# A change to a kernel

A Trainium2 kernel in Tile for eight cores. Each change is traced through the code before it is run; then its result is given, and at the end why.

## The inputs

From the reference program:

~~~python
D_MODEL = 1024
BATCH = 1
SEQ = 512
DEPTH = 1
CHUNK = 64
N_HEADS = 8
HEAD_DIM = 64
D_ATTN = N_HEADS * HEAD_DIM
LEFT_CHUNKS = 8
BAND = (LEFT_CHUNKS + 1) * CHUNK
REL_CLIP = 128
N_REL = 2 * REL_CLIP + 1
D_CONV = D_MODEL // 2
CONV_W = 31
N_BRANCH = 2
D_IN = 2 * D_CONV + 3 * D_ATTN + N_BRANCH * D_MODEL
PEER_HEADS = 8
PEER_NKEYS = 128
PEER_N = PEER_NKEYS * PEER_NKEYS
PEER_DQ = 256
PEER_DH = PEER_DQ // 2
PEER_TOPK = 16
PEER_BLOCK = 128
EPS = 1e-6
NEG_INF = -1e30
kernel_name = 'hybrid_conv_chunkattn_peer_adaln'
_drawn_inputs = setup_float32
def setup_float32(seed: int = 0) -> dict:
    key = jax.random.key(0)
    ks = jax.random.split(key, 24)
    f32 = jnp.float32
    def nrm(k, shape, scale):
        return jax.random.normal(k, shape, f32) * scale
    L, D = DEPTH, D_MODEL
    return {
        'x': nrm(ks[0], (BATCH, SEQ, D), 1.0),
        'c': nrm(ks[1], (BATCH, D), 1.0),
        'w_ada': nrm(ks[2], (L, D, 6 * D), 0.5 * D ** -0.5),
        'b_ada': nrm(ks[3], (L, 6 * D), 0.02),
        'norm1_g': 1.0 + nrm(ks[4], (L, D), 0.1),
        'norm2_g': 1.0 + nrm(ks[5], (L, D), 0.1),
        'w_in': nrm(ks[6], (L, D, D_IN), D ** -0.5),
        'conv_dw': nrm(ks[7], (L, CONV_W, D_CONV), CONV_W ** -0.5),
        'conv_b': nrm(ks[8], (L, D_CONV), 0.02),
        'conv_ln_g': 1.0 + nrm(ks[9], (L, D_CONV), 0.1),
        'conv_ln_b': nrm(ks[10], (L, D_CONV), 0.02),
        'w_conv_out': nrm(ks[11], (L, D_CONV, D), D_CONV ** -0.5),
        'q_norm_g': 1.0 + nrm(ks[12], (L, HEAD_DIM), 0.1),
        'k_norm_g': 1.0 + nrm(ks[13], (L, HEAD_DIM), 0.1),
        'rel_bias': nrm(ks[14], (L, N_HEADS, N_REL), 0.5),
        'w_attn_out': nrm(ks[15], (L, D_ATTN, D), D_ATTN ** -0.5),
        'w_out': nrm(ks[16], (L, D, D), D ** -0.5),
        'peer_wq': nrm(ks[17], (L, D, PEER_HEADS * PEER_DQ), D ** -0.5),
        'peer_keys': nrm(ks[18], (L, PEER_HEADS, 2, PEER_NKEYS, PEER_DH), PEER_DH ** -0.5),
        'peer_u': nrm(ks[19], (L, PEER_N, D), D ** -0.5),
        'peer_v': nrm(ks[20], (L, PEER_N, D), PEER_HEADS ** -0.5),
    }
def setup_float32(seed=0):
    import zlib
    import numpy as np
    out = dict(_drawn_inputs(seed))
    spreads = {}
    factors = {'b_ada': 4.096,
     'norm1_g': 4.14,
     'norm2_g': 2.697,
     'conv_b': 8.0,
     'conv_ln_g': 4.216,
     'conv_ln_b': 23.077,
     'q_norm_g': 8.0,
     'k_norm_g': 8.0,
     'rel_bias': 4.995}
    for name, (base, spread) in spreads.items():
        noise = np.random.default_rng([zlib.crc32(name.encode()), seed]).standard_normal(out[name].shape)
        drawn = base * np.exp(spread * noise) if base else spread * noise
        out[name] = __import__('jax').numpy.asarray(drawn.astype(out[name].dtype))
    for name, factor in factors.items():
        out[name] = (out[name] * factor).astype(out[name].dtype)
    return out
def setup_inputs():
    return {k: jnp.asarray(v).astype(jnp.bfloat16) for k, v in setup_float32(0).items()}
~~~

## The kernel

This version passes the check below. Parts that the changes do not touch are left out, as marked.

~~~python
from concourse import mybir
import concourse.bass as bass
from concourse.masks import make_identity
BF = mybir.dt.bfloat16
F32 = mybir.dt.float32
U32 = mybir.dt.uint32
ALU = mybir.AluOpType
AF = mybir.ActivationFunctionType
AX = mybir.AxisListType
EN = mybir.EngineType
GROUPS = [list(range(8))]
EPS = 1e-6
NEG = -3.0e38
def input_shard_spec():
    eight = ("core_a", "core_b", "hbm")
    return {
        "peer_u": (None, eight, None),
        "peer_v": (None, eight, None),
    }
def kernel(tc, ins, outs):
    nc = tc.nc
    V, S, T, P, Q = nc.vector, nc.scalar, nc.tensor, nc.gpsimd, nc.sync
    def exchange(dst, src, **kw):
        red = "reduce" in kw
        with tc.collective(replica_groups=GROUPS, shared_outs=[dst], shared_ins=[src] if red else [], sems=1) as cc:
            (r,) = cc.sems
            inc = cc.remote_dma_broadcast_einops(dst, src, remote_sem=r, **kw)
            cc.wait_inc(r, inc, acquire=[dst], acquire_for_writing=[src] if red else [])
    def exchanges(*parts):
        with tc.collective(replica_groups=GROUPS, shared_outs=[p[0] for p in parts], sems=len(parts)) as cc:
            incs = []
            for (dst, src, kw), r in zip(parts, cc.sems):
                incs.append((r, cc.remote_dma_broadcast_einops(dst, src, remote_sem=r, **kw), dst))
            for r, inc, dst in incs:
                cc.wait_inc(r, inc, acquire=[dst])
    x, w_in = ins["x"], ins["w_in"]
    with tc.sbuf_pool(name="const", bufs=1) as cst, tc.sbuf_pool(name="big", bufs=1) as big, \
            tc.psum_pool(name="ps", bufs=8) as psp, tc.tile_pool(name="dr", bufs=1, space=bass.MemoryType.DRAM) as drp, \
            tc.manual_schedule(engines={EN.PE, EN.Activation, EN.DVE, EN.SP, EN.Pool}):
        def bank(dt=F32):
            return psp.tile([128, 512] if dt == F32 else [128, 1024], dt, tag="b", name="b")
        wa = big.tile([128, 16384], BF, tag="r1", name="xa")
# ... lines 43 to 47 left out
        ust = big.tile([128, 16, 1024], BF, tag="r2", name="ust")
        wy = big.tile([128, 16, 1024], BF, tag="wv", name="wy")
        wco, wao, wot = wy[:, 0:4, :], wy[:, 4:8, :], wy[:, 8:16, :]
        wqh = cst.tile([128, 8, 256], BF, name="wqh")
        keyT = cst.tile([128, 2, 128], BF, name="keyT")
        fr = tc.sbuf_pool(name="front", bufs=1)
        frp = fr.__enter__()
        ccol = frp.tile([128, 8], BF, name="ccol")
        S.dma_start(out=ccol[:], in_=ins["c"][0, :].rearrange("(p b) -> p b", b=8))
        epst = cst.tile([128, 1], F32, name="epst")
        V.memset(epst[:], EPS)
        dmy = cst.tile([128, 1], F32, name="dmy")
        S.activation(out=dmy[:], in_=epst[:], func=AF.Tanh)
        S.dma_start(out=xt[:, 2, :], in_=x[0, 256:384, :])
        brows = frp.tile([56, 128], BF, name="brows")
        brows2 = frp.tile([16, 128], BF, name="brows2")
        rows_of = lambda n: ins[n][0, :].rearrange("(b p) -> b p", p=128)
        S.dma_start(out=brows[0:48, :], in_=rows_of("b_ada"))
        S.dma_start(out=brows[48:56, :], in_=rows_of("norm1_g"))
        ident = cst.tile([128, 128], BF, name="ident")
        make_identity(nc, ident[:])
        rb = frp.tile([1, 257], BF, name="rb")
        ppid = nc.gpsimd.partition_id()
        P.dma_start(out=rb[:], in_=ins["rel_bias"][0, bass.ds(ppid, 1), :])
        flip = cst.tile([128, 128], BF, name="flip")
        P.memset(flip[:], 0.0)
        P.affine_select(out=flip[:], in_=flip[:], compare_op=ALU.not_equal, fill=1.0, base=-127,
                        pattern=[[1, 128]], channel_multiplier=1)
        cw = frp.tile([16, 2, 64], BF, name="cw")
        P.memset(cw[:], 0.0)
        def load_x(t):
            Q.dma_start(out=xt[:, t, :], in_=x[0, 128 * t:128 * t + 128, :])
        def load_ada(h):
            w = 256 + 256 * h
            Q.dma_start(out=wad[h], in_=ins["w_ada"][0, :, bass.ds(pid * w + 2048 * h, w)].rearrange("(p b) n -> p b n", b=8))
# ... lines 83 to 87 left out
        Q.dma_start(out=cw[0:15, :, :], in_=ins["conv_dw"][0, 0:30, bass.ds(pid * 64, 64)].rearrange("(a b) c -> a b c", b=2))
        Q.dma_start(out=cw[15:16, 0, :], in_=ins["conv_dw"][0, 30:31, bass.ds(pid * 64, 64)])
        def wcol(dst, base, n):
            Q.dma_start(out=dst, in_=w_in[0, :, bass.ds(pid * n + base, n)].rearrange("(b p) n -> p b n", p=128))
        for j in range(2):
            wcol(wqkv[:, :, 64 * j:64 * j + 64], 1024 + 512 * j, 64)
        qkg = frp.tile([128, 2, 64], BF, name="qkg")
        for j, n in enumerate(("q_norm_g", "k_norm_g")):
            P.dma_start(out=qkg[:, j, :], in_=ins[n][0:1, :].to_broadcast([128, 64]))
        P.dma_start(out=brows2[0:8, :], in_=rows_of("norm2_g"))
        P.dma_start(out=brows2[8:12, :], in_=rows_of("conv_ln_g"))
        P.dma_start(out=brows2[12:16, :], in_=rows_of("conv_ln_b"))
        cbrow = frp.tile([1, 64], BF, name="cbrow")
        xoT = frp.tile([128, 8, 4, 16], F32, name="xoT")
        kst = frp.tile([128, 2, 128], BF, name="kst")
        def loads_a():
            for j in range(2):
                wcol(wab[:, :, 64 * j:64 * j + 64], 512 * j, 64)
            for j in range(2):
                wcol(wgt[:, :, 128 * j:128 * j + 128], 2560 + 1024 * j, 128)
            load_ada(1)
            Q.dma_start(out=fdr[:], in_=frow[:])
            Q.dma_start(out=cbrow[:], in_=ins["conv_b"][0:1, bass.ds(pid * 64, 64)])
            load_u(0)
            fap = fdr[:]
            Q.dma_start(out=mb[:], in_=bass.AP(fap.tensor, fap.offset, [[1, 128], [1, 512]]))
            Q.dma_start(out=wao, in_=ins["w_attn_out"][0].rearrange("(b p) n -> p b n", p=128))
        def load_wot(j, n):
            Q.dma_start(out=wot[:, j:j + n, :], in_=ins["w_out"][0, 128 * j:128 * (j + n), :].rearrange("(b p) n -> p b n", p=128))
        def load_u(i, n=4):
            Q.dma_start(out=ust[:, i:i + n, :],
                        in_=ins["peer_u"][0, 128 * i:128 * (i + n), :].rearrange("(i j) d -> j i d", j=128))
        def loads_b():
            load_wot(7, 1)
            load_u(4, 1)
            load_u(5, 1)
            load_u(6, 2)
            Q.dma_start(out=kst[:], in_=ins["peer_keys"][0, bass.ds(pid, 1)].rearrange("h z k d -> k (h z) d"))
            load_u(8, 1)
            load_u(9, 1)
            load_u(10, 2)
            load_u(12, 1)
            Q.dma_start(out=wqh[:], in_=ins["peer_wq"][0, :, bass.ds(pid * 256, 256)].rearrange("(b p) n -> p b n", p=128))
        identf = cst.tile([128, 128], F32, name="identf")
        V.tensor_copy(out=identf[:], in_=ident[:])
        onesf = cst.tile([128, 128], F32, name="onesf")
        V.memset(onesf[:], 1.0)
        onesb = cst.tile([128, 128], BF, name="onesb")
        V.memset(onesb[:], 1.0)
        meanb = cst.tile([128, 128], BF, name="meanb")
        V.memset(meanb[:], 1.0 / 1024)
        mhalf = cst.tile([128, 1], F32, name="mhalf")
        V.memset(mhalf[:], -0.5)
        cf = frp.tile([128, 3, 8], F32, name="cf")
        chl = frp.tile([128, 8, 2], BF, name="chl")
        S.activation(out=cf[:, 0, :], in_=ccol[:], func=AF.Tanh, scale=0.5)
        S.activation(out=dmy[:], in_=epst[:], func=AF.Sqrt)
        V.scalar_tensor_tensor(out=cf[:, 1, :], in0=cf[:, 0, :], scalar=1.0, in1=ccol[:], op0=ALU.add, op1=ALU.mult)
        V.tensor_scalar(out=cf[:, 2, :], in0=cf[:, 1, :], scalar1=0.5, scalar2=None, op0=ALU.mult)
        V.tensor_copy(out=chl[:, :, 0], in_=cf[:, 2, :])
        V.tensor_tensor(out=chl[:, :, 1], in0=cf[:, 2, :], in1=chl[:, :, 0], op=ALU.subtract)
        fdr = drp.tile([1, 640], BF, name="fdr")
        mb = frp.tile([128, 512], BF, name="mb")
        frow = frp.tile([1, 640], BF, name="frow")
        rc = frp.tile([128, 2], BF, name="rc")
        f1 = tc.sbuf_pool(name="f1", bufs=1)
        f1p = f1.__enter__()
        ss = frp.tile([128, 4], F32, name="ss")
        rs = frp.tile([128, 2, 4], F32, name="rs")
        rh = frp.tile([128, 4], BF, name="rh")
        junk = f1p.tile([128, 1024], BF, tag="rsb", name="junk")
        dg = f1p.tile([128, 8, 128], BF, tag="dg", name="dg")
        xT = ust[:, 8:12, :].rearrange("p i d -> p (i d)").rearrange("p (b l) -> p b l", b=8)
        def turn_x(t, copy):
            pt = bank(BF)
            for b in range(8):
                T.transpose(pt[:, 128 * b:128 * b + 128], xt[:, t, 128 * b:128 * b + 128], ident[:])
            copy(out=xT[:, :, 128 * t:128 * t + 128], in_=pt[:].rearrange("p (b l) -> p b l", b=8))
        def square(t):
            S.activation(out=junk[:], in_=xt[:, t, :], func=AF.Square, accum_out=ss[:, t:t + 1])
        def modcols(h, summed=True):
            n = 2 + 2 * h
            pm = bank()
            for k in range(n):
                for b in range(8):
                    T.matmul(pm[:, 2 * k:2 * k + 2], lhsT=wad[h][:, b, 128 * k:128 * k + 128], rhs=chl[:, b, :], start=b == 0, stop=b == 7)
            if not summed:
                return pm
            mc = frp.tile([128, n], F32, name="mc%d" % h)
            V.tensor_reduce(out=mc[:], in_=pm[:, 0:2 * n].rearrange("p (k z) -> p k z", z=2), axis=AX.X, op=ALU.add)
            return mc
        pdm = bank()
        def warm(n, w=512):
            for k in range(n):
                T.matmul(pdm[:, 0:w], lhsT=ident[:], rhs=xt[:, 0, 0:w], start=True, stop=True)
        square(0)
        square(2)
        V.scalar_tensor_tensor(out=wa[:, 2048:3072], in0=xt[:, 1, :], scalar=1.0, in1=xt[:, 1, :], op0=ALU.mult, op1=ALU.mult, accum_out=ss[:, 1:2])
# ... lines 186 to 191 left out
        modx = cst.tile([128, 8, 2], F32, name="modx")
        exchange(modx[:], mc[:], repeat="R p f -> S p R f")
        V.tensor_copy(out=wqkv[0:1, 0, 128:129], in_=mc[0:1, 0:1])
# ... lines 195 to 197 left out
        S.activation(out=rs[:, 0, :], in_=ss[:], func=AF.Sqrt, scale=1.0 / 1024, bias=epst[:])
        pt = bank(BF)
        T.transpose(pt[:, 0:56], brows[:], ident[0:56, 0:56])
        bc = cst.tile([128, 72], F32, name="bc")
        V.tensor_copy(out=bc[:, 0:56], in_=pt[:, 0:56])
        turn_x(3, S.copy)
        mod = cst.tile([128, 48], F32, name="mod")
        a1 = cst.tile([128, 8], F32, name="a1")
        V.tensor_tensor(out=mod[:, 0:16], in0=modx[:].rearrange("p r f -> p (r f)"), in1=bc[:, 0:16], op=ALU.add)
        V.scalar_tensor_tensor(out=a1[:], in0=mod[:, 8:16], scalar=1.0, in1=bc[:, 48:56], op0=ALU.add, op1=ALU.mult)
        for k in range(2):
            T.transpose(pt[:, 100 + 2 * k:101 + 2 * k], rb[:, 128 - 128 * k:256 - 128 * k], ident[0:1, 0:1])
        V.tensor_copy(out=rc[:], in_=pt[:, 100:104].rearrange("p (a b) -> p a b", b=2)[:, :, 0])
        T.transpose(pt[:, 64:80], brows2[:], ident[0:16, 0:16])
        pt0 = pt
        T.transpose(pt[:, 80:96], cw[:].rearrange("a b c -> a (b c)"), ident[0:16, 0:16])
        warm(3)
        psm = bank()
        for k in range(2):
            T.matmul(psm[0:1, 128 * k:128 * k + 128], lhsT=rc[:, k:k + 1], rhs=flip[:], start=True, stop=True)
        id2 = frp.tile([128, 64], BF, name="id2")
        P.tensor_tensor(out=id2[:], in0=ident[:, 0:64], in1=ident[:, 64:128], op=ALU.add)
        dtap = frp.tile([128, 16, 64], BF, name="dtap")
        V.reciprocal(out=rs[:, 0, :], in_=rs[:, 0, :])
        V.tensor_copy(out=rh[:], in_=rs[:, 0, :])
        V.tensor_tensor(out=rs[:, 1, :], in0=rs[:, 0, :], in1=rh[:], op=ALU.subtract)
        P.tensor_tensor(out=dg[:], in0=ident[:].unsqueeze(1).to_broadcast([128, 8, 128]),
                        in1=rs[:].rearrange("p z t -> p (z t)").unsqueeze(2).to_broadcast([128, 8, 128]), op=ALU.mult)
        P.tensor_copy(out=xoT[:], in_=xT.rearrange("p b (t s k) -> p b t s k", t=4, s=8)[:, :, :, bass.ds(ppid, 1), :].rearrange("p b t s k -> p b t (s k)"))
        qk = frp.tile([128, 4, 128], F32, name="qk")
        vv = frp.tile([128, 4, 64], BF, name="vv")
        bis = frp.tile([128, 192], F32, name="bis")
        hh = f1p.tile([128, 8, 512], BF, name="hh")
        with tc.sbuf_pool(name="hp", bufs=1) as hp:
            whi = hp.tile([128, 8, 192], BF, name="whi")
            wlo = hp.tile([128, 8, 128], BF, name="wlo")
            shl = hp.tile([128, 2, 8], BF, name="shl")
            rbs = hp.tile([128, 512], F32, name="rbs")
            prb, pbi = bank(), bank()
            pq = [bank() for _ in range(4)]
            def wide(b):
                xs = hp.tile([128, 512], F32, name="xs", bufs=3)
                if b in (5, 7):
                    P.tensor_tensor(out=xs[:], in0=xT[:, b, :], in1=rbs[:], op=ALU.mult)
                else:
                    V.tensor_tensor(out=xs[:], in0=xT[:, b, :], in1=prb[:], op=ALU.mult)
                if b == 7:
                    P.tensor_scalar(out=hh[:, b, :], in0=xs[:], scalar1=a1[:, b:b + 1], scalar2=mod[:, b:b + 1], op0=ALU.mult, op1=ALU.add)
                else:
                    S.activation(out=hh[:, b, :], in_=xs[:], func=AF.Identity, scale=a1[:, b:b + 1], bias=mod[:, b:b + 1])
            for b in range(8):
                S.activation(out=whi[:, b, :], in_=wqkv[:, b, :], func=AF.Copy, scale=a1[:, b:b + 1])
            for b in range(8):
                V.scalar_tensor_tensor(out=wlo[:, b, :], in0=wqkv[:, b, 0:128], scalar=a1[:, b:b + 1], in1=whi[:, b, 0:128], op0=ALU.mult, op1=ALU.subtract)
                if b == 0:
                    wtap = hp.tile([128, 16], F32, name="wtap")
                    V.tensor_scalar(out=wtap[:], in0=pt[:, 80:96], scalar1=0.5, scalar2=None, op0=ALU.mult)
                    P.tensor_tensor(out=dtap[:], in0=id2[:].unsqueeze(1).to_broadcast([128, 16, 64]),
                                    in1=wtap[:].unsqueeze(2).to_broadcast([128, 16, 64]), op=ALU.mult)
                if b == 1:
                    V.tensor_copy(out=shl[:, 0, :], in_=mod[:, 0:8])
                    V.tensor_tensor(out=shl[:, 1, :], in0=mod[:, 0:8], in1=shl[:, 0, :], op=ALU.subtract)
                for t in range(4):
                    T.matmul(pq[t][:, 0:192], lhsT=xT[:, b, 128 * t:128 * t + 128], rhs=whi[:, b, :], start=b == 0, stop=False)
                    T.matmul(pq[t][:, 0:128], lhsT=xT[:, b, 128 * t:128 * t + 128], rhs=wlo[:, b, :], start=False, stop=b == 7)
                if b == 1:
                    for t in range(4):
                        for z in range(2):
                            T.matmul(prb[:, 128 * t:128 * t + 128], lhsT=onesb[:], rhs=dg[:, 4 * z + t, :], start=z == 0, stop=z == 1)
                    S.copy(out=rbs[:], in_=prb[:])
                if b == 5:
                    for c in range(8):
# ... lines 270 to 282 left out
        ssq = frp.tile([128, 8], F32, name="ssq")
        sq = f1p.tile([128, 8, 64], F32, tag="rsb", name="sq")
# ... lines 285 to 287 left out
        iom = cst.tile([128, 128, 16], BF, name="iom")
        a2 = cst.tile([128, 8], F32, name="a2")
        ga1 = cst.tile([128, 8], F32, name="ga1")
        f2 = tc.sbuf_pool(name="f2", bufs=1, reuse_waits="tile")
        f2p = f2.__enter__()
        gq = f2p.tile([128, 64], F32, name="gq")
        P.tensor_tensor(out=gq[:], in0=qkg[:, 0, :], in1=qkg[:, 1, :], op=ALU.mult)
        P.tensor_scalar(out=gq[:], in0=gq[:], scalar1=0.125, scalar2=None, op0=ALU.mult)
        pm2 = modcols(1, False)
        pab = bank()
        for b in range(8):
            T.matmul(pab[:], lhsT=wab[:, b, :], rhs=hh[:, b, :], start=b == 0, stop=b == 7)
        qk8 = qk[:].rearrange("p t (a d) -> p (t a) d", a=2)
        V.tensor_tensor(out=sq[:, 4:8, :], in0=qk8[:, 4:8, :], in1=qk8[:, 4:8, :], op=ALU.mult)
        V.tensor_reduce(out=ssq[:, 4:8], in_=sq[:, 4:8, :], axis=AX.X, op=ALU.add)
        rq = f2p.tile([128, 4, 2], F32, name="rq")
        S.activation(out=rq[:].rearrange("p t a -> p (t a)"), in_=ssq[:], func=AF.Sqrt, scale=1.0 / 64, bias=epst[:])
        mc2 = frp.tile([128, 4], F32, name="mc2")
        V.tensor_reduce(out=mc2[:], in_=pm2[:, 0:8].rearrange("p (k z) -> p k z", z=2), axis=AX.X, op=ALU.add)
        modx2 = cst.tile([128, 8, 4], F32, name="modx2")
        V.tensor_copy(out=bc[:, 56:72], in_=pt0[:, 64:80])
        for t in range(2):
            V.scalar_tensor_tensor(out=vv[:, t, :], in0=pq[t][:, 128:192], scalar=rs[:, 0, t:t + 1], in1=bis[:, 128:192], op0=ALU.mult, op1=ALU.add)
        V.reciprocal(out=rq[:], in_=rq[:])
        u2 = frp.tile([128, 544], BF, name="u2")
        P.memset(u2[:], 0.0)
        tb = f1p.tile([64, 512], F32, tag="dg", name="tb")
        S.activation(out=tb[:], in_=pab[64:128, :], func=AF.Tanh, scale=0.5)
        qn = f2p.tile([128, 2, 4, 64], F32, name="qn")
        hl5 = f2p.tile([128, 4, 5, 64], BF, name="hl5")
        qk4 = qk[:].rearrange("p t (a d) -> p t a d", a=2)
        P.tensor_tensor(out=qn[:, 0], in0=qk4[:, :, 0, :], in1=rq[:, :, 0:1].to_broadcast([128, 4, 64]), op=ALU.mult)
        P.tensor_copy(out=hl5[:, :, 0, :], in_=qn[:, 0])
        P.tensor_tensor(out=hl5[:, :, 1, :], in0=qn[:, 0], in1=hl5[:, :, 0, :], op=ALU.subtract)
        V.tensor_tensor(out=qn[:, 1], in0=qk4[:, :, 1, :], in1=gq[:].unsqueeze(1).to_broadcast([128, 4, 64]), op=ALU.mult)
        V.tensor_tensor(out=qn[:, 1], in0=qn[:, 1], in1=rq[:, :, 1:2].to_broadcast([128, 4, 64]), op=ALU.mult)
        V.tensor_copy(out=hl5[:, :, 2, :], in_=qn[:, 1])
        V.tensor_copy(out=hl5[:, :, 3, :], in_=hl5[:, :, 2, :])
        V.tensor_tensor(out=hl5[:, :, 4, :], in0=qn[:, 1], in1=hl5[:, :, 2, :], op=ALU.subtract)
        gr = frp.tile([128, 8, 2, 64], BF, name="gr")
        send = frp.tile([128, 2, 4, 64], BF, name="send")
        recv = frp.tile([64, 2, 8, 64], BF, name="recv")
        for t in range(2, 4):
            V.scalar_tensor_tensor(out=vv[:, t, :], in0=pq[t][:, 128:192], scalar=rs[:, 0, t:t + 1], in1=bis[:, 128:192], op0=ALU.mult, op1=ALU.add)
        gs = frp.tile([128, 2, 512], BF, name="gs")
        def gate(j, pg=None, b0=0, b1=8):
            pg = pg or bank()
            for b in range(b0, b1):
                T.matmul(pg[:], lhsT=wgt[:, b, 128 * j:128 * j + 128], rhs=hh[:, b, :], start=b == 0, stop=b == 7)
            return pg
        def gate_act(j, pg):
            S.activation(out=gs[:, j, :].rearrange("p (s t k) -> p s t k", s=8, t=4),
                         in_=pg[:].rearrange("p (t s k) -> p s t k", t=4, s=8), func=AF.Tanh, scale=0.5)
        pg0 = gate(0)
        P.tensor_copy(out=wco[0:1, 0, 0:1], in_=hl5[0:1, 0, 1, 0:1])
        Q.dma_start(out=wco, in_=ins["w_conv_out"][0].rearrange("(b p) n -> p b n", p=128))
        load_wot(0, 2)
        load_wot(2, 3)
        both = tc.collective(replica_groups=GROUPS, shared_outs=[modx2[:], recv[:, 1], recv[:, 0], gr[:]], sems=4)
        cc = both.__enter__()
        incs = [cc.remote_dma_broadcast_einops(modx2[:], mc2[:], remote_sem=cc.sems[0], repeat="R p f -> S p R f")]
        qkT = f2p.tile([128, 3, 512], BF, name="qkT")
        for j in (1, 2, 0):
            w = 64 if j == 2 else 128
            pt = bank(BF)
            for t in range(4):
                T.transpose(pt[0:w, 128 * t:128 * t + 128], hl5[:, t, 2 * j:2 * j + w // 64, :].rearrange("p a d -> p (a d)"), ident[:])
            (S.copy if j == 2 else V.tensor_copy)(out=qkT[0:w, j, :], in_=pt[0:w, 0:512])
        gate_act(0, pg0)
        pg1 = gate(1, None, 0, 4)
        ut = big.tile([128, 8, 16, 128], BF, tag="ut", name="ut")
        ublk = iter(range(16))
        def turned(i=None):
            i = next(ublk) if i is None else i
            pu = bank(BF)
            for b in range(8):
                T.transpose(pu[:, 128 * b:128 * b + 128], ust[:, i, 128 * b:128 * b + 128], ident[:])
            return i, pu
        def settle(p, e):
            i, pu = p
            (V.tensor_copy if e == "v" else S.copy)(out=ut[:, :, i, :], in_=pu[:].rearrange("p (b e) -> p b e", b=8))
        pr = wa[:, 0:2048].rearrange("p (t n) -> p t n", t=4)
        st = f2p.tile([128, 4, 3], F32, name="st")
        pcv = bank()
        def conv(t):
            for p in range(16):
                T.matmul(pcv[:, 64 * t:64 * t + 64], lhsT=u2[:, 128 * t + 2 * p:128 * t + 2 * p + 128], rhs=dtap[:, p, :], start=p == 0, stop=False)
            T.matmul(pcv[:, 64 * t:64 * t + 64], lhsT=onesb[0:1, :], rhs=cbrow[:], start=False, stop=True)
        V.memset(mb[64:128, 448:512], -1.0e30)
        def score(t):
            n = 128 * t + 128
            psc = bank()
            T.matmul(psc[:, 0:n], lhsT=qkT[:, 0, 128 * t:n], rhs=qkT[:, 1, 0:n], start=True, stop=False)
            T.matmul(psc[:, 0:n], lhsT=qkT[0:64, 0, 128 * t:n], rhs=qkT[0:64, 2, 0:n], start=False, stop=False)
            T.matmul(psc[:, 0:n], lhsT=flip[:], rhs=mb[:, 512 - n:512], start=False, stop=True)
            V.tensor_reduce(out=st[:, t, 0:1], in_=psc[:, 0:n], axis=AX.X, op=ALU.max, negate=True)
            S.activation(out=pr[:, t, 0:n], in_=psc[:, 0:n], func=AF.Exp, bias=st[:, t, 0:1], accum_out=st[:, t, 1:2])
        pT = wa[:, 6144:8192].rearrange("p (t k n) -> p t k n", t=4, k=4)
        def turn(t):
            pt = bank(BF)
            for k in range(t + 1):
                T.transpose(pt[:, 128 * k:128 * k + 128], pr[:, t, 128 * k:128 * k + 128], ident[:])
            V.tensor_copy(out=pT[:, t, 0:t + 1, :], in_=pt[:, 0:128 * t + 128].rearrange("p (k q) -> p k q", q=128))
        score(0)
        V.scalar_tensor_tensor(out=u2[0:64, 30:542], in0=tb[:], scalar=1.0, in1=pab[0:64, :], op0=ALU.add, op1=ALU.mult)
        P.tensor_copy(out=u2[64:128, 29:541], in_=u2[0:64, 30:542])
# ... lines 394 to 400 left out
        conv(3)
        S.copy(out=send[:, 1], in_=pcv[:, 0:256].rearrange("p (t c) -> p t c", t=4))
        turn(2)
        turn(3)
        po = bank()
        for t in range(4):
            for k in range(t + 1):
                T.matmul(po[:, 64 * t:64 * t + 64], lhsT=pT[:, t, k, :], rhs=vv[:, k, :], start=k == 0, stop=k == t)
        V.reciprocal(out=st[:, :, 2], in_=st[:, :, 1])
        V.tensor_tensor(out=send[:, 0], in0=po[:, 0:256].rearrange("p (t c) -> p t c", t=4),
                        in1=st[:, :, 2:3].to_broadcast([128, 4, 64]), op=ALU.mult)
# ... lines 412 to 415 left out
        for z in (1, 0):
            incs.append(cc.remote_dma_broadcast_einops(recv[:, z], send[:, z], remote_sem=cc.sems[2 - z], rearrange=a2a))
            P.tensor_copy(out=wot[0:1, 6 - z, 0:1], in_=send[0:1, z, 0, 0:1])
            load_wot(6 - z, 1)
        cc.wait_inc(cc.sems[1], incs[1], acquire=[recv[:, 1]])
        f2.__exit__(None, None, None)
        f1.__exit__(None, None, None)
        f2 = tc.sbuf_pool(name="f3", bufs=1, reuse_waits="tile")
        f2p = f2.__enter__()
        bns = f2p.tile([64, 6], F32, name="bns")
        mv = f2p.tile([64, 4], F32, name="mv")
        rc_, ra_ = recv[:, 1].rearrange("p r c -> p (r c)"), recv[:, 0].rearrange("p r c -> p (r c)")
        V.bn_stats(out=bns[:], in_=rc_)
        V.bn_aggr(out=mv[:, 0:2], in_=bns[:])
        P.tensor_scalar(out=mv[:, 2:3], in0=mv[:, 1:2], scalar1=EPS, scalar2=None, op0=ALU.add)
        P.tensor_tensor(out=mv[:, 3:4], in0=mv[:, 2:3], in1=mhalf[0:64, :], op=ALU.pow)
        cc.wait_inc(cc.sems[0], incs[0], acquire=[modx2[:]])
        cc.wait_inc(cc.sems[2], incs[2], acquire=[recv[:, 0]])
        inc = cc.remote_dma_broadcast_einops(gr[:], gs[:], remote_sem=cc.sems[3], rearrange="R p g (S l) -> S p R g l")
        P.tensor_copy(out=wot[0:1, 7, 0:1], in_=gs[0:1, 1, 0:1])
        loads_b()
        cc.wait_inc(cc.sems[3], inc, acquire=[gr[:]])
        both.__exit__(None, None, None)
        x1p = cst.tile([128, 8, 4, 32], F32, name="x1p")
        P.memset(x1p[:], 0.0)
        h2a = cst.tile([128, 4, 8, 2, 64], BF, name="h2a")
        hx = [h2a[:, n].rearrange("p r b l -> p r (b l)") for n in range(4)]
        both = tc.collective(replica_groups=GROUPS, shared_outs=hx, sems=4)
        cc = both.__enter__()
        gather = lambda o, f, r: cc.remote_dma_broadcast_einops(o, f, remote_sem=r, repeat="R p f -> S p R f")
        zc = f2p.tile([64, 512], BF, name="zc")
        pa = bank(BF)
        for j in range(4):
            T.transpose(pa[:, 64 * j:64 * j + 64], ra_[:, 128 * j:128 * j + 128], ident[0:64, 0:64])
        aT = f2p.tile([128, 4, 64], BF, name="aT")
        V.tensor_scalar(out=zc[:], in0=rc_, scalar1=mv[:, 0:1], scalar2=mv[:, 3:4], op0=ALU.subtract, op1=ALU.mult)
        V.tensor_copy(out=aT[:], in_=pa[:, 0:256].rearrange("p (j l) -> p j l", j=4))
        pus = [turned()]
        pz = bank(BF)
        for j in range(4):
            T.transpose(pz[:, 64 * j:64 * j + 64], zc[:, 128 * j:128 * j + 128], ident[0:64, 0:64])
        pya, pyc = bank(), [bank(), bank()]
        for d in range(8):
            for j in range(4):
                T.matmul(pya[:, 64 * d:64 * d + 64], lhsT=wao[:, j, 128 * d:128 * d + 128], rhs=aT[:, j, :], start=j == 0, stop=j == 3)
        pus.append(turned())
        lnb = lambda z: bc[:, 64 + 4 * z:68 + 4 * z].unsqueeze(2).to_broadcast([128, 4, 64])
        tz = f2p.tile([128, 4, 64], F32, name="tz")
        vz = f2p.tile([128, 4, 64], F32, name="vz")
        V.tensor_tensor(out=vz[:], in0=pz[:, 0:256].rearrange("p (j l) -> p j l", j=4), in1=lnb(0), op=ALU.mult)
        V.tensor_tensor(out=vz[:], in0=vz[:], in1=lnb(1), op=ALU.add)
        S.activation(out=tz[:], in_=vz[:], func=AF.Tanh, scale=0.5)
        yT = f2p.tile([128, 4, 64], BF, name="yT")
        V.scalar_tensor_tensor(out=yT[:], in0=tz[:], scalar=1.0, in1=vz[:], op0=ALU.add, op1=ALU.mult)
# ... lines 470 to 472 left out
        m1 = f2p.tile([128, 8, 64], F32, name="m1")
        m2 = f2p.tile([128, 8, 64], F32, name="m2")
        mg = f2p.tile([128, 8, 64], BF, name="mg")
        v8 = lambda t: t[:, 0:512].rearrange("p (d l) -> p d l", d=8)
        V.scalar_tensor_tensor(out=m2[:], in0=gr[:, :, 1, :], scalar=1.0, in1=v8(pya), op0=ALU.add, op1=ALU.mult)
        for n in range(2):
            h = slice(4 * n, 4 * n + 4)
            V.scalar_tensor_tensor(out=m1[:, h], in0=gr[:, h, 0, :], scalar=1.0, in1=pyc[n][:, 0:256].rearrange("p (d l) -> p d l", d=4), op0=ALU.add, op1=ALU.mult)
        V.scalar_tensor_tensor(out=mg[:], in0=m1[:], scalar=0.5, in1=m2[:], op0=ALU.mult, op1=ALU.add)
        settle(pus.pop(0), "s")
        S.activation(out=dmy[:], in_=epst[:], func=AF.Sqrt)
# ... lines 484 to 487 left out
        V.tensor_tensor(out=mod[:, 16:48], in0=modx2[:].rearrange("p r f -> p (r f)"), in1=bc[:, 16:48], op=ALU.add)
        V.scalar_tensor_tensor(out=a2[:], in0=mod[:, 32:40], scalar=1.0, in1=bc[:, 56:64], op0=ALU.add, op1=ALU.mult)
        V.tensor_scalar(out=ga1[:], in0=mod[:, 16:24], scalar1=0.5, scalar2=None, op0=ALU.mult)
        gdr = drp.tile([1, 1024], F32, name="gdr")
        load_u(13, 1)
        pw = [bank(), bank()]
        for d in range(8):
            for j in range(8):
                T.matmul(pw[d // 4][:, 64 * (d % 4):64 * (d % 4) + 64], lhsT=wot[:, j, 128 * d:128 * d + 128], rhs=mg[:, j, :], start=j == 0, stop=j == 7)
        x1T = f2p.tile([128, 8, 64], F32, name="x1T")
        bch = lambda t, n: t[:, 4 * n:4 * n + 4].unsqueeze(2).to_broadcast([128, 4, 64])
        s1 = f2p.tile([128, 8, 64], BF, name="s1")
        for n in range(2):
            h = slice(4 * n, 4 * n + 4)
            V.tensor_tensor(out=m1[:, h], in0=pw[n][:, 0:256].rearrange("p (d l) -> p d l", d=4), in1=bch(ga1, n), op=ALU.mult)
            V.tensor_tensor(out=x1T[:, h], in0=m1[:, h], in1=xoT[:, h].rearrange("p b t k -> p b (t k)"), op=ALU.add)
            S.activation(out=s1[:, h], in_=x1T[:, h], func=AF.Square)
        pus += [turned() for _ in range(3)]
        pss = bank()
        for d in range(8):
            T.matmul(pss[:, 0:64], lhsT=meanb[:], rhs=s1[:, d, :], start=d == 0, stop=d == 7)
        for n in range(2):
            V.tensor_tensor(out=m2[:, 4 * n:4 * n + 4], in0=x1T[:, 4 * n:4 * n + 4], in1=bch(a2, n), op=ALU.mult)
        P.tensor_copy(out=x1p[:, :, :, 0:16], in_=x1T[:].rearrange("p d (t k) -> p d t k", t=4))
        r2 = f2p.tile([128, 64], F32, name="r2")
        S.activation(out=r2[:], in_=pss[:, 0:64], func=AF.Sqrt, bias=epst[:])
        while pus:
            settle(pus.pop(0), "s")
        V.reciprocal(out=r2[:], in_=r2[:])
        h2 = cst.tile([128, 8, 64], BF, name="h2")
        incs = []
        for n in range(4):
            h = slice(2 * n, 2 * n + 2)
            V.tensor_tensor(out=m1[:, h], in0=m2[:, h], in1=r2[:].unsqueeze(1).to_broadcast([128, 2, 64]), op=ALU.mult)
            V.tensor_tensor(out=h2[:, h], in0=m1[:, h], in1=mod[:, 24 + 2 * n:26 + 2 * n].unsqueeze(2).to_broadcast([128, 2, 64]), op=ALU.add)
            incs.append(gather(hx[n], h2[:, h].rearrange("p b l -> p (b l)"), cc.sems[n]))
        for n in range(4):
            cc.wait_inc(cc.sems[n], incs[n], acquire=[hx[n]])
        both.__exit__(None, None, None)
        ga2 = cst.tile([128, 1024], F32, name="ga2")
        def utr(last, engines):
            for e in engines:
                i = next(ublk)
                settle(turned(i), e)
                if i == last:
                    break
        utr(9, "svsvsvvsvsvs")
        x1k = cst.tile([128, 1024], F32, name="x1k")
# ... lines 536 to 543 left out
        V.tensor_copy(out=keyT[:], in_=pk[:, 0:256].rearrange("p (a b) -> p a b", a=2))
        utr(12, "vsvsvsv")
        f2.__exit__(None, None, None)
        fr.__exit__(None, None, None)
        with tc.sbuf_pool(name="ex", bufs=1, reuse_waits="tile") as ex, tc.sbuf_pool(name="lp", bufs=1, reuse_waits="tile") as lp:
            vt = big.tile([128, 16, 1024], BF, tag="wv", name="vt")
            P.tensor_copy(out=ust[0:1, 14, 0:1], in_=h2a[0:1, 0, 0, 0, 0:1])
            load_u(14, 2)
            P.tensor_copy(out=vt[0:1, 0, 0:1], in_=h2a[0:1, 0, 0, 0, 0:1])
# ... lines 553 to 556 left out
            gap = gdr[:]
            Q.dma_start(out=ga2[:], in_=bass.AP(gap.tensor, gap.offset, [[0, 128], [1, 1024]]))
            h2t = [h2a[:, b // 2, :, b % 2, :].rearrange("p r (t k) -> p t r k", t=4) for b in range(8)]
            qT = ex.tile([128, 2, 512], BF, name="qT")
            pqq = [bank(), bank()]
            for b in range(8):
                for z in range(2):
                    T.matmul(pqq[z][:], lhsT=wqh[:, b, 128 * z:128 * z + 128], rhs=h2t[b], start=b == 0, stop=b == 7)
            V.tensor_copy(out=qT[:, 0, :], in_=pqq[0][:])
            S.copy(out=qT[:, 1, :], in_=pqq[1][:])
            utr(13, "s")
            S.activation(out=dmy[:], in_=epst[:], func=AF.Gelu)
            psc = []
            for g in range(2):
                ps = bank()
                for t in (2 * g, 2 * g + 1):
                    for z in range(2):
                        c = 256 * (t % 2) + 128 * z
                        T.matmul(ps[:, c:c + 128], lhsT=qT[:, z, 128 * t:128 * t + 128], rhs=keyT[:, z, :], start=True, stop=True)
                psc.append(ps)
            A = ust[:, 0:8, :].rearrange("p i d -> p (i d)").rearrange("p (i t) -> p i t", i=16)
            oh = ust[:, 8:16, :].rearrange("p i d -> p (i d)").rearrange("p (a z n k) -> p a z n k", a=2, z=2, n=128)
            xw = big.tile([128, 2, 4, 8, 16, 16], BF, tag="r1", name="xw")
            def act(i):
                pa = bank()
                for b in range(8):
                    T.matmul(pa[:], lhsT=ut[:, b, i, :], rhs=h2t[b], start=b == 0, stop=b == 7)
                S.activation(out=A[:, i, :], in_=pa[:], func=AF.Gelu)
            rows = [(0, 1, 16), (1, 1, 8), (2, 1, 5), (3, 1, 4), (4, 1, 3), (5, 3, 2), (8, 8, 1)]
            stm = ex.tile([128, 16, 16], BF, name="stm")
            dsm = ex.tile([128, 16, 16], BF, name="dsm")
            P.iota(iom[:], pattern=[[1, 128], [0, 16]], base=0, channel_multiplier=0, allow_small_or_imprecise_dtypes=True)
            pos, last = 0, 0
            for a0, na, nb in rows:
# ... lines 591 to 595 left out
            def route(tiles, mid):
                nt = len(tiles)
                m = 2 * nt
                sv = lp.tile([128, m, 16], F32, name="sv")
                si = lp.tile([128, m, 16], U32, name="si")
                ws_ = [lp.tile([128, 128], F32, name="wk%d" % j, bufs=1) for j in range(m)]
                src = lambda j: psc[tiles[j // 2] // 2][:, 256 * (tiles[j // 2] % 2) + 128 * (j % 2):][:, 0:128]
                for j in range(m):
                    V.max(out=sv[:, j, 0:8], in_=src(j))
# ... lines 605 to 613 left out
                cand = lp.tile([128, nt, 50], F32, name="cand")
# ... lines 615 to 621 left out
                sf = lp.tile([128, m, 16], BF, name="sf")
                P.tensor_copy(out=sf[:], in_=si[:])
                sf4 = sf[:].rearrange("p (h z) a -> p h z a", z=2)
                dl = lp.tile([128, nt, 16], BF, name="dl")
                P.tensor_copy(out=dl[:, :, 0:1], in_=sf4[:, :, 0, 0:1])
                P.tensor_tensor(out=dl[:, :, 1:16], in0=sf4[:, :, 0, 1:16], in1=sf4[:, :, 0, 0:15], op=ALU.subtract)
                dlm = lp.tile([128, nt, 16, 16], BF, name="dlm")
                P.tensor_copy(out=dlm[:], in_=dl[:].unsqueeze(3).to_broadcast([128, nt, 16, 16]))
                sfm = lp.tile([128, nt, 16, 16], BF, name="sfm")
                P.tensor_copy(out=sfm[:], in_=sf4[:, :, 1, :].unsqueeze(3).to_broadcast([128, nt, 16, 16]))
                top = lp.tile([128, nt, 16], F32, name="top")
                ti = lp.tile([128, nt, 16], U32, name="ti")
                wc = lp.tile([128, nt, 50], F32, name="wc")
# ... lines 635 to 640 left out
                e = lp.tile([128, nt, 16], F32, name="e")
                es = lp.tile([128, 2, nt], F32, name="es")
                V.tensor_tensor(out=e[:], in0=top[:], in1=top[:, :, 0:1].to_broadcast([128, nt, 16]), op=ALU.subtract)
                mid()
                S.activation(out=e[:], in_=e[:], func=AF.Exp)
# ... lines 646 to 649 left out
                L = lp.tile([128, nt, 3, 16], BF, name="L")
                tf = lp.tile([128, nt, 16], BF, name="tf")
                V.tensor_copy(out=tf[:], in_=ti[:])
                g4 = [128, nt, 16, 16]
                ge = lp.tile(g4, BF, name="ge")
                pd = lp.tile(g4, BF, name="pd")
                bk = lp.tile([128, nt, 16], BF, name="bk")
                over = lambda t: t.unsqueeze(2).to_broadcast(g4)
                const = lambda t: t.unsqueeze(1).to_broadcast(g4)
                ak = "p h a k -> p h k a"
                V.tensor_tensor(out=ge[:], in0=over(tf[:]), in1=const(stm[:]), op=ALU.is_ge)
                V.tensor_tensor(out=pd[:], in0=ge[:], in1=const(dsm[:]), op=ALU.mult)
                with nc.allow_low_precision(reason="sums of key indices below 128 are exact"):
                    V.tensor_reduce(out=bk[:], in_=pd[:].rearrange(ak), axis=AX.X, op=ALU.add)
                    V.tensor_tensor(out=pd[:], in0=ge[:], in1=dlm[:], op=ALU.mult)
                    V.tensor_reduce(out=L[:, :, 0, :], in_=pd[:].rearrange(ak), axis=AX.X, op=ALU.add)
                    V.tensor_tensor(out=bk[:], in0=tf[:], in1=bk[:], op=ALU.subtract)
                    V.tensor_tensor(out=ge[:], in0=over(bk[:]), in1=const(iom[:, 0:16, :]), op=ALU.is_equal)
                    V.tensor_tensor(out=pd[:], in0=ge[:], in1=sfm[:], op=ALU.mult)
# ... lines 669 to 672 left out
                lr = lp.tile([16 * nt, 8, 48], BF, name="lr")
                exchange(lr[:], L[:].rearrange("p t q c -> p t (q c)"), rearrange="R (S k) t f -> S (t k) R f")
                return lr
            def lists(tiles, lr):
                n = 16 * len(tiles)
                pl = bank(BF)
                ls = lp.tile([n, 3, 8, 16], BF, name="ls")
                V.tensor_copy(out=ls[:], in_=lr[:].rearrange("p r (q c) -> p q r c", q=3))
                for q in range(3):
                    T.transpose(pl[:, n * q:n * q + n], ls[:, q].rearrange("p r c -> p (r c)"), ident[0:n, 0:n])
                lt = lp.tile([128, 3, n], BF, name="lt")
                V.tensor_copy(out=lt[:], in_=pl[:, 0:3 * n].rearrange("p (q l) -> p q l", q=3))
                return lt
            def onehots(t, lt, c):
                oi, oj = oh[:, t % 2, 0], oh[:, t % 2, 1]
                mid = lambda q: lt[:, q, 16 * c:16 * c + 16].unsqueeze(1).to_broadcast([128, 128, 16])
                V.tensor_tensor(out=oj, in0=iom[:], in1=mid(1), op=ALU.is_equal)
                V.tensor_tensor(out=oi, in0=iom[:], in1=mid(0), op=ALU.is_equal)
                V.tensor_tensor(out=oi, in0=oi, in1=mid(2), op=ALU.mult)
            def spread(t):
                oi, oj = oh[:, t % 2, 0], oh[:, t % 2, 1]
                for g in range(4):
                    pw = bank()
                    for q in range(4):
                        k = 4 * g + q
                        T.matmul(pw[:, 128 * q:128 * q + 128], lhsT=oj[:, :, k], rhs=oi[:, :, k], start=True, stop=True)
                    S.copy(out=xw[:, 0, t, :, :, 4 * g:4 * g + 4], in_=pw[:].rearrange("p (t c i) -> p c i t", t=4, c=8))
                f = lambda a: a.rearrange("p r i l -> p r (i l)")
                exchange(f(xw[:, 1, t]), f(xw[:, 0, t]), rearrange="R p S f -> S p R f")
            def gated(t, i0=0, i1=16):
                av = A[:, i0:i1, 128 * t:128 * t + 128].rearrange("p i (r k) -> p i r k", r=8)
                V.tensor_tensor(out=av, in0=av, in1=xw[:, 1, t, :, i0:i1].rearrange("p r i k -> p i r k"), op=ALU.mult)
            red = ex.tile([128, 1024], BF, name="red")
            fib = ex.tile([128, 1024], BF, name="fib")
            own = lambda a, t: a[32 * t:32 * t + 16, :]
            def down(t, n, w=512):
                acc = bank()
                for i in range(16):
                    T.matmul(acc[:, 0:w], lhsT=A[:, i, 128 * t:128 * t + 128], rhs=vt[:, i, w * n:w * n + w], start=i == 0, stop=i == 15)
                return acc
            def reduced(t, accs, cols):
                part = lp.tile([128, 1024], BF, name="part", bufs=2)
                for c, acc in zip(cols, accs):
                    V.tensor_tensor(out=part[:, c:c + 512], in0=acc[:], in1=ga2[:, c:c + 512], op=ALU.mult)
                c = slice(cols[0], cols[-1] + 512)
                exchange(own(red, t)[:, c], part[:, c], reduce="R (S k) d -> S k d", op=ALU.add)
            def final(t, c0=0, c1=1024):
                c = slice(c0, c1)
                V.tensor_tensor(out=own(fib, t)[:, c], in0=own(red, t)[:, c], in1=own(x1k, t)[:, c], op=ALU.add)
                ev = every[32 * t:32 * t + 16, :, c]
                exchange(ev, own(fib, t)[:, c], repeat="R p f -> S p R f")
                Q.dma_start(out=outs[0][0, 128 * t:128 * t + 128, c].rearrange("(r k) d -> k r d", r=8), in_=ev)
            nxt = iter(range(16))
            acts = lambda n: [act(next(nxt)) for _ in range(n)]
            def mid():
                acts(7)
                utr(15, "ssss")
            lr = route([0, 1, 2, 3], mid)
            acts(3)
            lt = lists([0, 1, 2, 3], lr)
            acts(1)
            every = big.tile([128, 8, 1024], BF, tag="ut", name="every")
            onehots(0, lt, 0)
            acts(2)
            spread(0)
            onehots(1, lt, 1)
            acts(3)
            spread(1)
            gated(0, 0, 12)
            gated(0, 12, 16)
            a00 = down(0, 0)
            onehots(2, lt, 2)
            spread(2)
            a01 = down(0, 1)
            gated(1)
            onehots(3, lt, 3)
            a10 = down(1, 0)
            reduced(0, [a00, a01], [0, 512])
            spread(3)
            a11 = down(1, 1)
            gated(2)
            final(0)
            a20 = down(2, 0)
            reduced(1, [a10, a11], [0, 512])
            a21 = down(2, 1)
            gated(3)
            final(1)
            b0 = down(3, 0)
            reduced(2, [a20, a21], [0, 512])
            b1 = [down(3, 2 + n, 256) for n in range(2)]
            part = lp.tile([128, 1024], BF, name="part", bufs=2)
            halves = [slice(0, 512), slice(512, 1024)]
            ev = [every[96:112, :, c] for c in halves]
            rd, fb, xk = ([own(a, 3)[:, c] for c in halves] for a in (red, fib, x1k))
            pp = [part[:, c] for c in halves]
            scatter = lambda n, r: cc.remote_dma_broadcast_einops(rd[n], pp[n], remote_sem=r, reduce="R (S k) d -> S k d", op=ALU.add)
            gather = lambda o, f, r: cc.remote_dma_broadcast_einops(o, f, remote_sem=r, repeat="R p f -> S p R f")
            V.tensor_tensor(out=pp[0], in0=b0[:], in1=ga2[:, 0:512], op=ALU.mult)
            V.tensor_tensor(out=own(fib, 2), in0=own(red, 2), in1=own(x1k, 2), op=ALU.add)
            e2 = every[64:80, :, :]
            with tc.collective(replica_groups=GROUPS, shared_outs=[e2, rd[0]], shared_ins=[pp[0]], sems=2) as cc:
                ig = gather(e2, own(fib, 2), cc.sems[0])
                ir = scatter(0, cc.sems[1])
                cc.wait_inc(cc.sems[0], ig, acquire=[e2])
                cc.wait_inc(cc.sems[1], ir, acquire=[rd[0]], acquire_for_writing=[pp[0]])
            Q.dma_start(out=outs[0][0, 256:384, :].rearrange("(r k) d -> k r d", r=8), in_=e2)
            for n in range(2):
                V.tensor_tensor(out=part[:, 512 + 256 * n:768 + 256 * n], in0=b1[n][:, 0:256], in1=ga2[:, 512 + 256 * n:768 + 256 * n], op=ALU.mult)
            V.tensor_tensor(out=fb[0], in0=rd[0], in1=xk[0], op=ALU.add)
            store = lambda n: Q.dma_start(out=outs[0][0, 384:512, halves[n]].rearrange("(r k) d -> k r d", r=8), in_=ev[n])
            with tc.collective(replica_groups=GROUPS, shared_outs=[rd[1]] + ev, shared_ins=[pp[1]], sems=3) as cc:
                ir = scatter(1, cc.sems[0])
                i0 = gather(ev[0], fb[0], cc.sems[1])
                cc.wait_inc(cc.sems[0], ir, acquire=[rd[1]], acquire_for_writing=[pp[1]])
                V.tensor_tensor(out=fb[1][:, 0:352], in0=rd[1][:, 0:352], in1=xk[1][:, 0:352], op=ALU.add)
                P.tensor_tensor(out=fb[1][:, 352:512], in0=rd[1][:, 352:512], in1=xk[1][:, 352:512], op=ALU.add)
                i1 = gather(ev[1], fb[1], cc.sems[2])
                cc.wait_inc(cc.sems[1], i0, acquire=[ev[0]])
                store(0)
                cc.wait_inc(cc.sems[2], i1, acquire=[ev[1]])
                store(1)
~~~

## The check

Each version is built for the chip and then run in the instruction-level simulator with its race detector on. The run must end, and the outputs must be finite and agree with the reference within bounds. A version can fail by a data race, a semaphore race, a deadlock, NaN or inf, wrong values, a read of memory that it has not written, or a refusal by the build. The simulator fills memory that was never written with NaN and refuses most reads of bytes that still belong to an earlier tile. Tile gives a tile its slot at its first write; tiles of one tag take their slots in the order in which the code first writes them, while other ready work may be reordered; a deadlock over slots is found when the kernel is built. The race detector takes semaphore waits and drains, with what follows from them, as order. Queue order serves between TensorE's matmuls and transposes, except in the row-tile case below; on another engine it does not order a compute instruction's write after an earlier compute instruction's read, whatever the distance. It also counts as data races, when nothing orders them, two engines on one PSUM bank and 32-partition quadrant, reads included; two matmuls from different row tiles of one tiling mode into one bank and quadrant; and two Pool instructions in which different Q7 cores both read or both write the same 16 partitions, the cores being counted from each operand's start partition. A wait on an engine's compute instruction covers its earlier compute instructions. Most reads of SBUF or PSUM bytes last written under another tensor's name are refused, padding included.

## Change 1, to the kernel above

~~~diff
--- before.py
+++ after.py
@@ -359,13 +359,16 @@
         ublk = iter(range(16))
         def turned(i=None):
             i = next(ublk) if i is None else i
-            pu = bank(BF)
+            pu = [bank(BF), bank(BF)]
             for b in range(8):
-                T.transpose(pu[:, 128 * b:128 * b + 128], ust[:, i, 128 * b:128 * b + 128], ident[:])
+                for z in range(2):
+                    r = slice(64 * z, 64 * z + 64)
+                    T.transpose(pu[z][:, 64 * b:64 * b + 64], ust[r, i, 128 * b:128 * b + 128], ident[r, r])
             return i, pu
         def settle(p, e):
             i, pu = p
-            (V.tensor_copy if e == "v" else S.copy)(out=ut[:, :, i, :], in_=pu[:].rearrange("p (b e) -> p b e", b=8))
+            for z in range(2):
+                (V.tensor_copy if e == "v" else S.copy)(out=ut[:, :, i, 64 * z:64 * z + 64], in_=pu[z][:, 0:512].rearrange("p (b e) -> p b e", b=8))
         pr = wa[:, 0:2048].rearrange("p (t n) -> p t n", t=4)
         st = f2p.tile([128, 4, 3], F32, name="st")
         pcv = bank()
~~~

### Trace

1. The diff, in order.
 - `turned`: `pu` becomes two `bank(BF)` tiles, PSUM tag "b", `bufs=8`. Eight 128-row transposes become sixteen with 64 input rows each, from `ust[r, i, ...]` against `ident[r, r]`, into columns 64b..64b+63 of `pu[z]`.
 - `settle`: one evacuation becomes two, each from `pu[z][:, 0:512]` into `ut[:, :, i, 64z:64z+64]`.
 - No semaphore, SBUF tile or pool is added.

2. Shapes and values. For z=0, b=0, input [64,128] with identity [64,64] gives [128,64] in columns 0..63. For z=1, b=7, rows 64..127 give columns 448..511 of the second bank. `ident[64:128, 64:128]` is again an identity, starting at partition 64 like its partner, a legal row position. Output dtype matches the bf16 input. `settle` views 512 columns as (8, 64), and z=1 fills e=64..127, the same element order as the former whole block. Values hold.

3. Do the two row tiles collide? The Trainium skill's PSUM page forbids different row tiles in one bank at once. Here z=0 and z=1 write separate live tiles, so separate banks. Every pair written is an aligned word: unit step, 64 elements, even start. A later tenant of a bank has to wait for the evacuation, which itself waited for its transposes. No conflict arises between the pair.

4. Written before read? Each `pu[z]` has columns 0..511 filled by eight transposes, and only those are read. Columns 512..1023 are not read. Closed.

5. Bank supply with immediate settlement. `utr` calls `settle(turned(i), e)`, needing two banks, and the evacuations follow directly. In `mid`, `psc` holds two banks, an `act` one and the turn two: five of eight, with room for a second turn to wait on an ordinary release. Nothing sticks there.

6. Bank supply with deferred settlement, first part. `pus = [turned()]` holds 2. `pz` makes 3, `pya` 4, and `pus.append(turned())` 6. `pa` is released by the `aT` copy, issued earlier on V. After `vz` reads `pz`, 5 remain; `pyc` brings 7. If `pdm` still had a later `warm`, the sum is 8. This part fits.

7. After the merge, `m2` and `m1` release `pya` and `pyc`, and `settle(pus.pop(0), "s")` releases two. One entry, 2 banks, remains in `pus` by the printed lines; lines 484 to 487 are left out and could settle or add entries. `pw` adds 2: total 4.

8. `pus += [turned() for _ in range(3)]`. First turn: 6. Second: 8. The third needs banks, and can take those of `pw` once V has executed the two `V.tensor_tensor(out=m1[:, h], in0=pw[n]...)`. Those depend on `ga1` and earlier data, not on later PE work, so they do run. Third turn: 2 + 6 = 8 banks held by four unsettled entries.

9. Can `pss` then get a bank? `T.matmul(pss[:, 0:64], ...)` would be the ninth. Its slot must come from an entry of `pus`. The only printed release is `while pus: settle(pus.pop(0), "s")`, which sits on S after `S.activation(out=r2[:], in_=pss[:, 0:64], ...)`. S keeps written order under `manual_schedule`, which names Activation. So `pss` waits for a settle, the settle waits behind the `r2` activation, and that waits for `pss`: a cycle over slots. Before the change the same point held 4 + 1 = 5 banks, which explains why it built.

10. What would break the cycle? Only the hidden lines 484 to 487 emptying `pus` first: then 6 + 1 = 7, or 8 with `pdm` alive. The later `while pus` loop accepts any number of entries, so it does not decide. An added turn there would only tighten the shortage.

11. Remaining places: the later `down` phase and `route` no longer hold `pus`. `ust` is still read by PE only in `turned`, now as two halves, so the reloads' dependencies cover the same bytes.

12. Weighing: the arithmetic, alignment and row-tile separation look sound. The printed lines give nine banks wanted from eight at `pss`, with the release behind the reader, which would be found when the kernel is built. The residual doubt is the four unseen lines. A slot deadlock is forecast.

Verdict before the run: it deadlocks (chance of passing: 22 in 100).

### Result

The version deadlocked.

~~~text
concourse.bass_interp.DeadlockException: Deadlock detected!
Tile b_1114 (needed by I-1115, InstMatmult from kernel.py::511) is waiting for a slot of tag 'b' (without tag= or offset=, a tile's tag is its name) of pool 'ps' (bufs=8); all of that tag's slots are held by b_1060, b_1061, b_1078, b_1079, b_1096, b_1097, b_957, b_958.
If the tiles on a line above must be live at the same time, raise bufs= for their tag or give some of them another tag.
Core 0, ins I-1116, InstMatmult from kernel.py::511 deadlocked waiting for instruction I-1115, InstMatmult from kernel.py::511 to start in instruction I-1116
Core 0, ins I-1117, InstMatmult from kernel.py::511 deadlocked waiting for instruction I-1116, InstMatmult from kernel.py::511 to start in instruction I-1117
Core 0, ins I-1127, InstActivation from kernel.py::516 deadlocked waiting for instruction I-1122, InstMatmult from kernel.py::511 to complete in instruction I-1127
Core 0, ins I-1128, InstTensorCopy from kernel.py::371 deadlocked waiting for instruction I-1127, InstActivation from kernel.py::516 to start in instruction I-1128
Core 0, ins I-1129, InstTensorCopy from kernel.py::371 deadlocked waiting for instruction I-1128, InstTensorCopy fro
~~~

## Trying a fix

Step 9 found it: b_1114 is `pss` (line 511), the ninth bank; the eight holders form four two-bank entries, 957/958 likely the older one. I-1128 (line 371), the `settle` copy, follows I-1127, `r2` (line 516). One `settle` must precede `pss`. The message is cut.

~~~diff
--- before.py
+++ after.py
@@ -507,4 +507,5 @@
             S.activation(out=s1[:, h], in_=x1T[:, h], func=AF.Square)
         pus += [turned() for _ in range(3)]
+        settle(pus.pop(0), "s")
         pss = bank()
         for d in range(8):
~~~

The oldest entry is now copied out on S after the `s1` squares and before `r2`, without needing `pss`. Three entries hold six banks, and `pss` makes seven. The third turn was already placed in the failed run. The later loop drains the remaining three. No tile is added. The main risk is a second fault in code after line 511 that the deadlock hid, such as a race between row tiles or a shortage in the left-out lines. Chance of passing: 84 in 100.

The patched version passed the check.

The pass bears out the cause and shows no second fault behind the deadlock; the patched version was not run on a chip. The patch cures the fault and keeps the split transposes. It gives up one deferral: on S the two copies of one entry now stand ahead of the activation that writes `r2`. That 957/958 is the older entry was a guess resting on left-out lines, marked likely; the message gives names, not entries.

## Why change 1 failed

The rule comes from the kernel's code and the check's terms: a tile takes its slot at its first write, tag "b" has `bufs=8`, and Activation keeps the written order under `manual_schedule`. So a slot must not depend on a release that stands behind the new tile's own reader. One slot per entry protected these lines before the change: four deferred entries held four slots, and `pss` took a fifth.

On a chip. The build stops while the instructions are being ordered, so no program exists and nothing reaches a chip.

The trace in hindsight. The forecast was right, and by the real cause. Steps 8 and 9 decided it, with four entries holding eight banks, a ninth wanted for `pss`, and the release on S behind its reader.

Step 7 counted one entry left in `pus`, with the caveat that lines 484 to 487 were left out, and step 10 kept that doubt open. The result settles it: four pairs were held at `pss`, so those lines did not leave `pus` empty. That `pss` was the first tile to go without a slot agrees with step 8, where the third turn got its banks once `pw` was released. The patched version then ran the two row tiles in separate banks, as step 3 described, and the check reported no race and no wrong values.

Step 11 is false where it says that `ust` is read by PE only in `turned`: the views `xT`, `A` and `oh` lie in the same tile, and matmuls read them too. The change leaves those reads as they were, so the slip did not bear on the result.

To carry over. When a helper is made to take more slots of a fixed-size tag, count every caller that defers the release, and where the count passes `bufs`, check whether the releasing copies stand, by an engine's order or through other waits, behind any instruction that needs the next tile of that tag.
